# A change to a kernel

A Trainium2 kernel in raw Bass. Each change is traced through the code before it is run; then its result is given, and at the end why.

## The inputs

From the reference program:

~~~python
D_MODEL = 1024
BATCH = 1
SEQ = 512
DEPTH = 1
GRID_W = 64
ATT_HEADS = 8
ATT_KV_HEADS = 2
ATT_HEAD_DIM = 64
ATT_WIDTH = ATT_HEADS * ATT_HEAD_DIM
ATT_KV_WIDTH = ATT_KV_HEADS * ATT_HEAD_DIM
Q_BLOCK = 128
ROPE_THETA = 10000.0
HG_HEADS = 4
HG_DK = 128
HG_DV = 128
HG_WIDTH_K = HG_HEADS * HG_DK
HG_WIDTH_V = HG_HEADS * HG_DV
HG_CHUNK = 64
N_BRANCH = 2
IN_SPLITS = (ATT_WIDTH, ATT_KV_WIDTH, ATT_KV_WIDTH,
             HG_WIDTH_K, HG_WIDTH_K, HG_WIDTH_K, HG_WIDTH_V, HG_WIDTH_V,
             N_BRANCH * D_MODEL)
IN_WIDTH = sum(IN_SPLITS)
PEER_HEADS = 8
PEER_NKEYS = 128
PEER_N_EXPERTS = PEER_NKEYS * PEER_NKEYS
PEER_DKEY = 256
PEER_TOPK = 16
PEER_TOKEN_BLOCK = 128
PLE_DIM = 256
EPS = 1e-6
DEPTH_2 = 2
MIX_A = D_MODEL // 2
RET_HEADS = 4
RET_HEAD_DIM = (D_MODEL - MIX_A) // RET_HEADS
RET_WIDTH = RET_HEADS * RET_HEAD_DIM
IN_COLS = 2 * MIX_A + 4 * RET_WIDTH
CONV_WIDTH = 31
RET_CHUNK = 128
ROPE_BASE = 10000.0
S5_GROUP = 16
S5_STATE = 64
def setup_inputs(seed=0):
    out = dict(first_inputs(seed))
    for name, value in second_inputs(seed + 1).items():
        if name != "x":
            out[name + "_2"] = value
    return out
def setup_inputs(seed=0):
    import zlib
    import numpy as np
    out = dict(_drawn_inputs(seed))
    spreads = {}
    factors = {'norm_mix': 3.305,
     'q_norm': 8.0,
     'k_norm': 8.0,
     'hg_lb_raw': 6.599,
     'hg_out_norm': 11.364,
     'norm_ffn': 20.522,
     'norm_ple': 200.0,
     'conv_b_2': 8.0,
     'cln_g_2': 48.471,
     'cln_b_2': 200.0,
     's5_lam_re_2': 200.0,
     'norm_g_2': 4.999,
     'ada_b_2': 3.746,
     's5_lam_im_2': 64.0,
     's5_log_step_2': 64.0,
     's5_b_re_2': 64.0,
     's5_b_im_2': 64.0,
     's5_c_re_2': 64.0,
     's5_c_im_2': 64.0,
     's5_d_2': 3.492,
     'w_glu_a_2': 3.038,
     'w_glu_b_2': 8.0}
    for name, (base, spread) in spreads.items():
        noise = np.random.default_rng([zlib.crc32(name.encode()), seed]).standard_normal(out[name].shape)
        drawn = base * np.exp(spread * noise) if base else spread * noise
        out[name] = jnp.asarray(drawn.astype(out[name].dtype))
    for name, factor in factors.items():
        out[name] = (out[name] * factor).astype(out[name].dtype)
    return out
~~~

## The kernel

This version passes the check below. Parts that the changes do not touch are left out, as marked.

~~~python
from contextlib import ExitStack
import numpy as np
import concourse.bass as bass
from concourse import mybir
F32 = mybir.dt.float32
U32 = mybir.dt.uint32
ALU = mybir.AluOpType
ACT = mybir.ActivationFunctionType
AX = mybir.AxisListType
P = 128
S = 512
D = 1024
KT = D // P
TT = S // P
EPS = 1e-6
LN_EXP = "natural_log_exp_and_others"
AH, AKV, AD = 8, 2, 64
GH, GD = 4, 128
GC, GB = 64, 16
NCH, NBL = S // GC, GC // GB
PH, PK, PN, PX = 8, 16, 128, 128 * 128
RH = 4
MA = D // 2
CW = 31
FF = 4 * D
SG, SC, SP = 64, 16, 64
ST = 8
# ... lines 28 to 104 left out
        self.eng, self.sem, self.base, self.n = eng, sem, 0, 0
# ... lines 106 to 121 left out
        self.nc, self.dram, self.stages, self.spent = nc, dram, 0, []
# ... lines 123 to 125 left out
    def col(self, name, at=0, n=None):
        a, k = COL_AT[name]
        return self.cols[:, a + at:a + at + (k - at if n is None else n)]
# ... lines 129 to 132 left out
        self.sems, self.core = [], core
# ... lines 134 to 143 left out
    def sb(self, name, shape, dt=F32):
        return self.ctx.enter_context(self.nc.sbuf_tensor(name + self.tag, shape, dt))
    def ps(self, name, shape):
        return self.ctx.enter_context(self.nc.psum_tensor(name + self.tag, shape, F32))
    def sem(self, name):
        self.sems.append(self.nc.alloc_semaphore(name + self.tag))
        return self.sems[-1]
    def block(self):
        return self.ctx.enter_context(self.nc.Block())
def inverse_root(act, rstd, sums, n, eps, step, at):
    act.activation(rstd, sums, ACT.Ln, scale=1.0 / n, bias=eps).then_inc(step, 1)
    act.wait_ge(step, at + 1)
    return act.activation(rstd, rstd, ACT.Exp, scale=-0.5)
class Norm:
    def __init__(self, core, st, gain, sq, ms, landed, name="norm", rstd=None):
        self.core, self.gain, self.sq, self.ms, self.landed = core, gain, sq, ms, landed
        self.rstd = st.sb(name + "_rstd", [P, S])[:, :] if rstd is None else rstd
        self.squared, self.squared2, self.summed, self.logged, self.rooted, self.ready = (
            st.sem(f"{name}_{x}") for x in ("squared", "squared2", "summed", "logged", "rooted", "ready"))
# ... lines 163 to 174 left out
    def vector(self, dve, cols_landed):
        for k in range(1, KT, 2):
            dve.wait_ge(self.landed[k // 2], 16)
            dve.tensor_tensor(self.sq[:, k, :], self.core.xT[:, k, :], self.core.xT[:, k, :], ALU.mult).then_inc(self.squared2, 1)
        dve.wait_ge(cols_landed, 16)
        dve.wait_ge(self.rooted, 1)
        for k in range(KT):
            dve.scalar_tensor_tensor(self.core.hT[:, k, :], self.core.xT[:, k, :], self.gain[:, k:k + 1], self.rstd,
                                     ALU.mult, ALU.mult).then_inc(self.ready, 1)
class Sums:
    def __init__(self, core, st, ms, sq=None):
        self.core, self.ms, self.order = core, ms, range(KT)
        self.sq = st.sb("sums_sq", [P, 2, S]) if sq is None else sq
        self.squared, self.summed, self.logged = (st.sem(x) for x in ("sums_squared", "sums_summed", "sums_logged"))
# ... lines 189 to 198 left out
class Products:
    def __init__(self, core, st, gain, bias=None, out=None):
        self.core, self.gain, self.bias, self.out = core, gain, bias, core.hT if out is None else out
        self.order = range(KT)
        self.ready, self.scaled = st.sem("norm_ready"), st.sem("norm_scaled")
    def scalar(self, act):
        for n, k in enumerate(self.order):
            act.wait_ge(self.scaled, n + 1)
            h = self.out[:, k, :]
            act.activation(h, h, ACT.Identity, bias=self.bias[:, k:k + 1]).then_inc(self.ready, 1)
    def vector(self, dve):
        done = self.ready if self.bias is None else self.scaled
        for k in self.order:
            dve.scalar_tensor_tensor(self.out[:, k, :], self.core.xT[:, k, :], self.gain[:, k:k + 1], self.core.rstd[:, :],
                                     ALU.mult, ALU.mult).then_inc(done, 1)
# ... lines 214 to 218 left out
class Feed:
    def __init__(self, core, st, made, through, chunks, following):
        self.core, self.made, self.through, self.chunks, self.following = core, made, through, chunks, following
        self.ring = st.sb("ring", [P, 2, 2048])
        self.landed = [st.sem("w_landed0"), st.sem("w_landed1")]
        self.first = core.firsts
    def load(self, sp):
        for c in range(1, len(self.chunks)):
            if c >= 3:
                sp.wait_ge(self.made, self.through[c - 2])
            sp.dma_start(self.ring[:, (c - 1) % 2, :], self.chunks[c]).then_inc(self.landed[(c - 1) % 2], 16)
            if c == 2 and self.following is not None:
                sp.wait_ge(self.made, self.through[0])
                fetch_first(self.core, sp, self.following)
    def chunk(self, pe, c, wait):
        if c == 0:
            if wait:
                pe.wait_ge(self.core.first_landed, 16 * self.first)
            return self.core.first[:, :]
        if wait:
            pe.wait_ge(self.landed[(c - 1) % 2], 16 * ((c + 1) // 2))
        return self.ring[:, (c - 1) % 2, :]
def block_of(core, name, i):
    return core.dram[name][i * P:(i + 1) * P, :]
# ... lines 243 to 254 left out
JOB_K, JOB_V, JOB_F, JOB_HQ, JOB_HV, JOB_G, JOB_GATE0, JOB_UA, JOB_GATE1, JOB_UH, JOB_OUT, JOBS = (
    0, 3, 6, 14, 18, 22, 26, 34, 42, 50, 58, 66)
def chunk_of(n):
# ... lines 258 to 261 left out
    first, job = (0, 0) if n < JOB_UA else (19, JOB_GATE1) if n < JOB_UH else (25, JOB_OUT)
    return first + (n - job) // 2, (n - job) % 2
def first_mixer(core, following):
    dram = core.dram
    n = 2 * GH
    W = NCH * NBL
    with Stage(core) as st:
        other = st.sb("other", [P, KT * 256])
        ring = [core.first, other]
        hq, hg = st.sb("hq", [P, GH, S]), st.sb("hg", [P, GH, S])
        kf, lf = st.sb("kf", [P, 2, GH, S]), st.sb("lf", [P, 2, GH, S])
# ... lines 273 to 276 left out
        stat = st.sb("stat", [P, 3, 8])
# ... lines 278 to 296 left out
        rstd = core.rstd[:, :]
        at = sqh.rearrange("p (d t c) -> p d t c", d=2, t=TT)
        ebl = cut(2, 2, NCH)
        acc = st.ps("acc", [P, 2, S])
        bank = st.ps("bank", [P, 6, S])
# ... lines 302 to 312 left out
        (tables, c_landed, c_silu, multiplied, made, taken, added, merged, lb_step, lb_max, lb_exp) = (st.sem(x) for x in (
            "tables", "c_landed", "c_silu", "multiplied", "made", "taken", "added", "merged", "lb_step", "lb_max", "lb_exp"))
        (squared, summed, rooted, inverted, normed, turned, scaled2, rotated, v_turned, v_ready, forgot, kept, logged) = (st.sem(x) for x in (
            "squared", "summed", "rooted", "inverted", "normed", "turned", "scaled2", "rotated", "v_turned", "v_ready", "forgot", "kept", "logged"))
        (scored, unit_step, maxed, expd, scaled, transposed, copied, mixed, out_done) = (st.sem(x) for x in (
            "scored", "unit_step", "maxed", "expd", "scaled", "transposed", "copied", "mixed", "out_done"))
# ... lines 319 to 350 left out
        def _(pool):
            w = dram["ada_w"]
            pool.dma_start(c_row[:, :], dram["c_row"][:, :].partition_broadcast(P)).then_inc(c_landed, 16)
            pool.wait_ge(x_landed[KT // 2 - 1], 16)
            for m in range(N_ADA):
                if m >= 4:
                    pool.wait_ge(multiplied, m - 3)
                pool.dma_start(ada[:, m % 4, :], w[m // 2 * P:(m // 2 + 1) * P, m % 2 * D:(m % 2 + 1) * D]).then_inc(ada_landed[m % 4], 16)
# ... lines 359 to 365 stand in the diff
            c = x if d == 0 else NCH - 1 - x
            return c, GC * (c % 2)
        @block.tensor
        def _(pe):
# ... lines 370 to 444 left out
            def mix(j):
                pe.wait_ge(copied, 8 * j + 8)
                if j:
                    pe.wait_ge(out_done, 2 * j)
                for b in range(TT):
                    for a in range(2):
                        last = pe.matmul(bank[64 * a:64 * a + 64, 4 + a, :], v[:, b, 64 * a:64 * a + 64], probT[:, b, a, :],
                                         start=(b == 0), stop=(b == TT - 1))
                last.then_inc(mixed, 1)
            pe.wait_ge(rotated, 5)
            pe.wait_ge(v_ready, 1)
            for i in range(16):
                if i:
                    pe.wait_ge(expd, 2 * i)
                for u in (2 * i, 2 * i + 1):
                    j, a, t = place(u)
                    pe.matmul(bank[:, u % 2, :], qk[64 * a:64 * a + 64, 1 + j, t * P:(t + 1) * P], qk[64 * a:64 * a + 64, 0, :],
# ... lines 462 to 472 stand in the diff
            mix(3)
# ... lines 474 to 495 left out
            def key_values(h, lo, hi):
                if lo == 0:
                    pe.wait_ge(kdT_ready, 2 * h + 2)
                    if h == 0:
                        pe.wait_ge(out_done, 7)
                    else:
                        pe.wait_ge(state_new, 14 * h)
                else:
                    pe.wait_ge(state_new, 14 * h + 2 * lo)
                for x in range(lo, hi):
                    for d in range(2):
                        c, r_ = chunk(d, x)
                        last = pe.matmul(pst[:, c % 2, x % 4, :], kdT[r_:r_ + GC, d, c // 2, :], hv[r_:r_ + GC, c // 2, h * P:(h + 1) * P],
                                         start=True, stop=True, skip_group_check=True)
                last.then_inc(kv_made, 1)
# ... lines 511 to 536 left out
            filler(3)
            for h in range(GH):
# ... lines 539 to 546 stand in the diff
                across(h, 1, 5)
                filler(1)
# ... lines 549 to 552 left out
            pe.wait_ge(y_ready, GH)
# ... lines 554 to 562 left out
        def _(act):
# ... lines 564 to 587 left out
            act.activation(v, bank[:, 5, :].rearrange("p (t c) -> p t c", t=TT), ACT.Copy).then_inc(v_ready, 1)
            take_square(5, 4)
            root(3)
            root(4)
            for i in range(n):
# ... lines 593 to 601 stand in the diff
                if j:
                    act.wait_ge(mixed, j)
                act.activation(probT[:, :, a, t * P:(t + 1) * P], bank[:, 2 + u % 2, :].rearrange("p (b q) -> p b q", b=TT),
                               ACT.Copy).then_inc(copied, 1)
            def out(x):
                j, a = divmod(x, 2)
                act.wait_ge(mixed, j + 1)
                act.activation(ya[64 * a:64 * a + 64, j, :], bank[64 * a:64 * a + 64, 4 + a, :], ACT.Copy).then_inc(out_done, 1)
            def take_later(x):
# ... lines 611 to 615 left out
                elif x < JOB_GATE0:
                    take(x, hg[:, x - JOB_G, :]).then_inc(taken, 1)
                else:
                    take(x, mg[:, x - JOB_GATE0, :]).then_inc(taken, 1)
            act.preload_act_table_set(LN_EXP)
            for u in range(32):
                act.wait_ge(maxed, u + 1)
                if u >= 4:
                    act.wait_ge(transposed, u - 3)
# ... lines 625 to 630 stand in the diff
                    copy(u - 3)
                    copy(u - 2)
# ... lines 633 to 709 left out
        def _(dve):
# ... lines 711 to 724 left out
            def modulate(count):
                for _ in range(count):
                    m = rows_left.pop(0)
                    if m == 0:
                        dve.wait_ge(c_silu, 1)
                    dve.wait_ge(ada_landed[m % 4], 16 * (m // 4 + 1))
                    dve.scalar_tensor_tensor(ada[:, m % 4, :], ada[:, m % 4, :], 1.0, c_row[:, :], ALU.mult, ALU.mult,
                                             accum_out=core.mod[:, m:m + 1]).then_inc(multiplied, 1)
# ... lines 733 to 758 left out
            def forget(i):
                d, h = divmod(i, GH)
                dve.wait_ge(taken, JOB_F + i + 1)
                dve.tensor_scalar(lf[:, d, h, :], kf[:, d, h, :], r[:, 5, i:i + 1], r[:, 4, i:i + 1], ALU.mult, ALU.add).then_inc(forgot, 1)
                dve.wait_ge(forgot, i + 1)
                dve.tensor_scalar(kf[:, d, h, :], lf[:, d, h, :], -1.0, 1.0, ALU.mult, ALU.add).then_inc(kept, 1)
            for i in range(n):
                forget(i)
                modulate(3)
            step = Steps(dve, unit_step)
            def scale(u):
# ... lines 770 to 785 stand in the diff
                    dve.wait_ge(out_done, 8)
                    dve.wait_ge(logged, 2)
# ... lines 788 to 840 left out
            def states(h, lo, hi):
                dve.wait_ge(kv_made, 2 * h + (1 if lo == 0 else 2))
                for x in range(lo, hi):
                    for d in range(2):
                        c, _ = chunk(d, x)
                        if x == 0:
                            if h:
                                dve.wait_ge(o_done, h)
                            dve.tensor_copy(state[:, d, 0, :], pst[:, c % 2, 0, :]).then_inc(state_new, 1)
                        else:
                            dve.wait_ge(state_new, 14 * h + 2 * (x - 1) + d + 1)
                            dve.scalar_tensor_tensor(state[:, d, x, :], state[:, d, x - 1, :], ebl[:, h % 2, d, c:c + 1],
                                                     pst[:, c % 2, x % 4, :], ALU.mult, ALU.add).then_inc(state_new, 1)
# ... lines 854 to 859 left out
            def up(x):
# ... lines 861 to 866 left out
                else:
# ... lines 868 to 872 left out
                    dve.tensor_tensor(y, acc[:, x % 2, :], y, ALU.mult).then_inc(added, 1)
                    dve.wait_ge(added, KT + k + 1)
# ... lines 875 to 877 left out
            dve.memset(atb[:, :, :], 0.0).then_inc(zeroed, 1)
# ... lines 879 to 897 stand in the diff
                    gates_two(h + 1)
# ... lines 899 to 913 left out
def modulation_ends(core, dve, done):
# ... lines 915 to 917 left out
    scale = mod[:, :].rearrange("p (n c k) -> p n c k", c=3, k=KT)[:, :, 1, :]
    gain = core.gain[:, :].rearrange("p (n k) -> p n k", k=KT)
# ... lines 920 to 924 left out
RING, EARLY, GRP, AHEAD = 11, 10, 4, 2
# ... lines 926 to 931 left out
        s, before = queue.pop(0)
# ... lines 933 to 936 left out
def groups(unit):
    if unit <= LAST_PROJECT:
        return [(s, 2) for s in range(0, PK, 2)]
    if unit < UNITS - 1:
        return [(s, GRP) for s in range(0, PK, GRP)]
# ... lines 942 to 948 stand in the diff
        sc, rest = st.sb("sc", [P, 2, 2, PN]), st.sb("rest", [P, 2, PN])
        v, ixf = st.sb("v", [P, 2, PK]), st.sb("ixf", [P, 2, PK])
        ix = st.sb("ix", [P, 2, PK], U32)
        hit = st.sb("hit", [P, 2, PK, PK])
# ... lines 953 to 962 left out
        ring = [core.first[:, :], pair[:, EARLY, :]]
        slot = slots()
        diag = st.sb("diag", [P, RING, P])
        a, ge, wt = (st.sb(n, [P, PK]) for n in ("a", "ge", "wt"))
        acc = st.ps("acc", [P, 2, S])
        pt = st.ps("pt", [P, S])
        ps = st.ps("ps", [P, 2, PN])
# ... lines 970 to 975 stand in the diff
        (tables, made, taken, transposed, copied, scored, sc_ready, keyed, v_step, picked, summing, expd, dotted, gelu_done, wt_ready,
         diag_ready, used, tile_out, back, added, normed, first_made, first_taken, squared, summed, logged) = (st.sem(n) for n in (
             "tables", "made", "taken", "transposed", "copied", "scored", "sc_ready", "keyed", "v_step", "picked", "summing", "expd",
             "dotted", "gelu_done", "wt_ready", "diag_ready", "used", "tile_out", "back", "added",
# ... lines 980 to 986 left out
        def _(sp):
            sp.dma_start(keys[:, :, :], core.dram["sub_keys"].rearrange("p (h n) -> p h n", n=PN)).then_inc(tables, 16)
            sp.dma_start(iota[:, :], core.const("iota16")).then_inc(tables, 16)
            sp.dma_start(ring[1], w[P:2 * P, :]).then_inc(w_landed[1], 16)
# ... lines 991 to 997 stand in the diff
            for n in range(UNITS * PK):
                unit, s = divmod(n, PK)
# ... lines 1000 to 1002 left out
                if before == -1:
                    pool.wait_ge(made, 2 * PH)
# ... lines 1005 to 1011 left out
        def _(pe):
# ... lines 1013 to 1056 left out
            def turn_back(t):
                for n in range(2):
                    pe.wait_ge(tile_out, 2 * t + n + 1)
                    if t:
                        pe.wait_ge(added, 2 * t - 1 + n)
# ... lines 1062 to 1067 stand in the diff
                    for k in range(4 * n, 4 * n + 4):
                        last = pe.matmul(pt[:, t * P:(t + 1) * P], core.mats["ones"][:, :], h_tm[:, t, k * P:(k + 1) * P],
                                         start=(k == 0), stop=(k == KT - 1))
                last.then_inc(summed, 1)
# ... lines 1072 to 1084 left out
            for unit in range(UNITS):
# ... lines 1086 to 1093 left out
                for s0, size in groups(unit):
                    for s in range(s0, s0 + size):
                        n = unit * PK + s
                        first = h == 0 and s == 0
# ... lines 1098 to 1106 left out
                    end = s0 + size
                    if unit <= LAST_PROJECT and end in (4, 8):
                        project(unit + 4, end // 4 - 1)
                    if end == 12 and unit + AHEAD + 1 < UNITS:
                        score(unit + AHEAD + 1)
                    if end == 12 and unit == 0:
# ... lines 1113 to 1119 stand in the diff
            sum_squares(3)
        @block.scalar
        def _(act):
            def project(i):
                act.wait_ge(made, i + 1)
                act.activation(qT[:, i, :], acc[:, i % 2, :], ACT.Copy).then_inc(taken, 1)
# ... lines 1126 to 1130 left out
            def tokens(t):
                for half in range(2):
                    act.wait_ge(transposed, 2 * t + half + 1)
                    act.activation(h_tm[:, t, half * 512:(half + 1) * 512], pt[:, :], ACT.Copy).then_inc(copied, 1)
            def exponentials(unit):
                act.wait_ge(summing, unit + 1)
                act.activation(ex[:, :], ex[:, :], ACT.Exp, accum_out=tot[:, 0:1]).then_inc(expd, 1)
            def square(t):
                for n in range(2):
# ... lines 1140 to 1145 stand in the diff
                for half in range(2):
                    part = slice(half * 512, (half + 1) * 512)
                    act.activation(y_tm[:, t, part], po[:, t % 2, part], ACT.Copy).then_inc(tile_out, 1)
            for i in range(2):
                act.wait_ge(first_made, i + 1)
                act.activation(qT[:, i, 0:P], acc[:, i, 0:P], ACT.Copy).then_inc(first_taken, 1)
# ... lines 1152 to 1163 left out
            for unit in range(UNITS):
# ... lines 1165 to 1168 left out
                for s0, size in groups(unit):
# ... lines 1170 to 1174 left out
                    for s in range(size):
# ... lines 1176 to 1178 left out
                        act.activation(diag[:, at, :], ident[:, :], ACT.Copy,
                                       scale=wt[:, s0 + s:s0 + s + 1]).then_inc(diag_ready, 1)
                    end = s0 + size
                    if end == 4 and unit and place(unit - 1)[1] == PH - 1:
# ... lines 1183 to 1188 stand in the diff
                        score(unit + AHEAD + 1)
                    if end == PK and unit == 0:
                        tokens(1)
                    if end == 4 and unit in (LAST_PROJECT + 2, LAST_PROJECT + 3):
                        tokens(unit - LAST_PROJECT)
            square(2)
            out(UNITS - 1)
# ... lines 1196 to 1202 stand in the diff
            def best16(rows, top, where):
                for values, _, i in rows:
# ... lines 1205 to 1222 left out
            def pick_experts(unit):
# ... lines 1224 to 1231 left out
                step(dve.tensor_tensor(hit[:, :, :, :], hit[:, :, :, :], ixf[:, :, :].unsqueeze(2).to_broadcast([P, 2, PK, PK]), ALU.mult))
                step(dve.tensor_reduce(name[:, :, :], hit[:, :, :, :], AX.X, ALU.add))
                dve.scalar_tensor_tensor(idx[:, unit % (AHEAD + 1), :], name[:, 0, :], float(PN), name[:, 1, :],
                                         ALU.mult, ALU.add).then_inc(picked, 1)
# ... lines 1236 to 1241 stand in the diff
                    x = core.xT[:, 4 * n:4 * n + 4, t * P:(t + 1) * P]
                    dve.tensor_tensor(x, acc[:, n, :].rearrange("p (k s) -> p k s", k=4), x, ALU.add).then_inc(added, 1)
            for some in (slice(0, P), slice(P, S)):
                for k in range(KT):
                    dve.scalar_tensor_tensor(core.hT[:, k, some], core.xT[:, k, some], gain[:, k:k + 1], core.rstd[:, some],
                                             ALU.mult, ALU.mult).then_inc(normed, 1)
# ... lines 1248 to 1252 left out
            for unit in range(UNITS):
# ... lines 1254 to 1256 left out
                for s0, size in groups(unit):
# ... lines 1258 to 1266 left out
                    dve.tensor_tensor(wt[:, s0:s0 + size], ge[:, s0:s0 + size], weight[:, unit % (AHEAD + 1), s0:s0 + size],
                                      ALU.mult).then_inc(wt_ready, 1)
# ... lines 1269 to 1274 stand in the diff
                        if end == 4:
                            pick_keys(unit + AHEAD)
                        if end == 12:
                            pick_experts(unit + AHEAD)
# ... lines 1279 to 1328 stand in the diff
            for k in (KT - 2, KT - 1):
                act.wait_ge(added, k + 1)
                sums.square(act, k)
# ... lines 1332 to 1343 stand in the diff
    def __init__(self, core, st, feed, made):
        self.core, self.feed, self.made = core, feed, made
        self.sums = st.sb("weight_sums", [P, 2, 4, 512])
        self.ready = st.sem("sums_ready")
    def add(self, dve, c):
        if c >= 3:
            dve.wait_ge(self.made, self.feed.through[c - 2])
# ... lines 1351 to 1364 left out
    def sum(self, c, i):
        return lambda k: self.sums[:, c % 2, i - 1, k * P:(k + 1) * P]
LOW, HIGH = slice(0, S // 2), slice(S // 2, S)
def quarter(pe, out, weight, tokens, start):
    for k in range(4):
        last = pe.matmul(out, weight(k), tokens(k), start=(start and k == 0), stop=(k == 3), skip_group_check=True)
    return last
class Pairs:
    def __init__(self, core, st, feed, made, bank, h, th, u, v):
        self.feed, self.made, self.bank, self.h, self.th, self.u, self.v = feed, made, bank, h, th, u, v
        self.halves = Halves(core, st, feed, made)
        self.px, self.py = st.sb("px", [P, 2, S // 2]), st.sb("py", [P, 2, S // 2])
# ... lines 1377 to 1382 left out
    def first(self, pe, ready=None):
# ... lines 1384 to 1444 left out
def feed_forward_halves(core, layer, following):
    N1, HT = FF // P, FF // P // 2
    with Stage(core) as st:
# ... lines 1448 to 1453 left out
        bank = st.ps("bank", [P, 7, S])
        products = modulated(core, st, 2 * layer + 1)
        sums = Sums(core, st, st.ps("ms", [P, S])[:, :], sq=sq)
        sums.order = [0, 4, 1, 5, 2, 6, 3, 7]
        made, last_made, z_copied, v_step, a_ready, added = (
            st.sem(n) for n in ("made", "last_made", "z_copied", "v_step", "a_ready", "added"))
        chunks = [block_of(core, f"w_fc1_{layer}", i) for i in range(HT)] + [block_of(core, f"w_fc2_{layer}", i) for i in range(16)]
        feed = Feed(core, st, made, [n + 1 for n in range(32)], chunks, following)
        pairs = Pairs(core, st, feed, made, bank, core.hT, th, u1, v1)
        halves, px, py, x_made, y_made, x_copied, y_copied = (
            pairs.halves, pairs.px, pairs.py, pairs.x_made, pairs.y_made, pairs.x_copied, pairs.y_copied)
# ... lines 1465 to 1469 left out
        def _(pe):
# ... lines 1471 to 1474 left out
            for j in range(4):
# ... lines 1476 to 1478 left out
                for kk in range(4):
# ... lines 1480 to 1494 left out
                    first = quarter(pe, x[:, HIGH], halves.sum(n, 2), lambda k: t[:, 1, at + k, :], False)
# ... lines 1496 to 1596 left out
        bank = st.ps("bank", [P, 4, S])
        acc = st.ps("acc", [P, 3, S])
        products = modulated(core, st, 2 * layer + 1)
        sq = th[:, :, :, :].rearrange("p i k s -> p (i k s)")[:, 0:2 * S].rearrange("p (b s) -> p b s", b=2)
        sums = Sums(core, st, st.ps("ms", [P, S])[:, :], sq=sq)
        made, squared, added, v_step = (st.sem(n) for n in ("made", "squared", "added", "v_step"))
        chunks = [block_of(core, f"w_fc1_{layer}", i) for i in range(HT)] + [block_of(core, f"w_fc2_{layer}", i) for i in range(2 * KT)]
        feed = Feed(core, st, made, [n + 1 for n in range(len(chunks))], chunks, following)
# ... lines 1605 to 1689 left out
        gate, lift = st.sb("gate", [P, 2, S]), st.sb("lift", [P, 2, S])
        bank = st.ps("bank", [P, 4, S])
        sums = Sums(core, st, st.ps("ms", [P, S])[:, :])
        made, gated, mixed, added, v_step = (st.sem(n) for n in ("made", "gated", "mixed", "added", "v_step"))
        feed = Feed(core, st, made, [c + 1 for c in range(KT)], [block_of(core, "w_glu", i) for i in range(KT)], following)
# ... lines 1695 to 1767 left out
        mu, rstd, rh = (st.sb(n, [P, S]) for n in ("mu", "rstd", "rh"))
        acc = st.ps("acc", [P, 3, S])
# ... lines 1770 to 1776 left out
        products = modulated(core, st, 0)
        sums = Sums(core, st, pstat[:, :], sq=sq)
        feed = Feed(core, st, made, [2 * c + 2 for c in range(16)], [block_of(core, "w2", i) for i in range(16)], following)
# ... lines 1780 to 1825 left out
            def mix(u):
                h, m = divmod(u, TT)
                pe.wait_ge(weighted, u + 1)
                if m == 0 and h >= 2:
                    pe.wait_ge(r_done, h - 1)
                pe.matmul(po[:, h % 2, :], v[:, m, h * P:(h + 1) * P], w[:, u % 4, :], start=(m == 0),
                          stop=(m == TT - 1)).then_inc(mixed, 1)
# ... lines 1833 to 2041 left out
def reduced(dve, step, x, turns, exact=True):
# ... lines 2043 to 2055 left out
    dram = core.dram
# ... lines 2057 to 2069 left out
    k_landed, v_step, ready, done, tabled, a_step, sined, prepared = (st.sem(n) for n in (
        "k_landed", "powers_step", "powers_ready", "powers_done", "tabled", "a_step", "sined", "prepared"))
# ... lines 2072 to 2090 left out
        for sem in written:
# ... lines 2092 to 2120 left out
        act.activation(cos, cos, ACT.Sin, scale=-1.0, bias=quarter[:, 0:1]).then_inc(sined, 1)
# ... lines 2122 to 2125 left out
        step = step_of[0]
# ... lines 2127 to 2192 left out
        step = step_of[0]
# ... lines 2194 to 2208 left out
        for name, power, with_, first, second in (("tp", pb, b, ALU.add, ALU.subtract), ("w2", pc, cc, ALU.subtract, ALU.add)):
# ... lines 2210 to 2218 left out
def s5(core):
    with Stage(core) as st:
# ... lines 2221 to 2230 left out
        bank = st.ps("bank", [P, 8, 512])
# ... lines 2232 to 2238 left out
        products = modulated(core, st, 2)
        products.order = order
# ... lines 2241 to 2374 left out
        def _(act):
# ... lines 2376 to 2387 left out
            def own_weights(i, part):
# ... lines 2389 to 2391 left out
                dst = dm[:, i % 3, :, 4 * part * SC:4 * (part + 1) * SC].rearrange("p g (t c) -> p t g c", t=4)
# ... lines 2393 to 2400 left out
            for n in range(8):
                kk, part = divmod(n, 2)
                act.wait_ge(put, n + 1)
                dst = h2[:, 8 * kk:8 * kk + 8, 4 * part * SC:4 * (part + 1) * SC].rearrange("p g (t c) -> p t g c", t=4)
# ... lines 2405 to 2418 left out
            for n in range(0, 8, 2):
                for par in range(2):
                    dst, src = rows_back(n, par)
# ... lines 2422 to 2424 left out
        def _(dve):
# ... lines 2426 to 2473 left out
            for n in range(1, 8, 2):
                for par in range(2):
                    dst, src = rows_back(n, par)
                    dve.wait_ge(back, n + 1)
                    dve.tensor_copy(dst, src).then_inc(back_copied[1], 1)
def final_norm(core, out):
    with Stage(core) as st:
        products = Products(core, st, core.col("norm_f"), out=core.xT)
# ... lines 2482 to 2492 left out
def lay_out_more(f, d):
# ... lines 2494 to 2497 left out
    gate, proj = by_chunks(f["ple_gate"][0], 256), by_chunks(f["ple_proj"][0], D)
# ... lines 2499 to 2502 left out
    val, gate = w[:, 0:MA], w[:, MA:2 * MA]
# ... lines 2504 to 2518 left out
def build(nc, dram, out):
    core = Core(nc, dram)
    with ExitStack() as ctx:
        def sb(name, shape):
            return ctx.enter_context(nc.sbuf_tensor(name, shape, F32))
        core.xT = sb("xT", [P, KT, S])
        core.hT = sb("hT", [P, KT, S])
        core.cols = sb("cols", [P, N_COLS])
        core.mats = {n: sb(n, [P, P]) for n in ("ident", "ones", "ones64", "rot_att")}
        core.eps = sb("eps", [P, 1])
        core.rstd = sb("rstd", [P, S])
        core.first = sb("first", [P, 2048])
        core.scratch = nc.dram_tensor("s5_tables", (ROUNDS * P, N_TABLE), F32).ap()
# ... lines 2532 to 2539 stand in the diff
        glu_halves(core, block_of(core, "w_fc1_1", 0))
# ... lines 2541 to 2582 left out
def kernel(**inputs):
# ... lines 2584 to 2587 left out
    dram = {n: nc.dram_tensor("in_" + n, v.shape, F32, kind="ExternalInput").ap() for n, v in arrays.items()}
# ... lines 2589 to 2593 left out
~~~

## The check

Each version is built for the chip and then run in the instruction-level simulator with its race detector on. The run must end, and the outputs must be finite and agree with the reference within bounds. A version can fail by a data race, a semaphore race, a deadlock, NaN or inf, wrong values, a read of memory that it has not written, or a refusal by the build. The simulator fills memory that was never written with NaN and refuses most reads of bytes that still belong to an earlier tile. The race detector takes semaphore waits and drains, with what follows from them, as order. Queue order serves between TensorE's matmuls and transposes, except in the row-tile case below; on another engine it does not order a compute instruction's write after an earlier compute instruction's read, whatever the distance. It also counts as data races, when nothing orders them, two engines on one PSUM bank and 32-partition quadrant, reads included; two matmuls from different row tiles of one tiling mode into one bank and quadrant; and two Pool instructions in which different Q7 cores both read or both write the same 16 partitions, the cores being counted from each operand's start partition. A wait on an engine's compute instruction covers its earlier compute instructions. Most reads of SBUF or PSUM bytes last written under another tensor's name are refused, padding included.

## Change 1, to the kernel above

~~~diff
--- before.py
+++ after.py
@@ -359,7 +359,7 @@
         def place(u):
             return u // 8, u % 2, u // 2 % 4
         def beside(i):
-            return JOB_HV + i - i // 4 - 1 if i % 4 else None
+            return None if i in (5, 9, 13, 15) else JOB_HV + i - sum(i > x for x in (5, 9, 13))
         def rows(d, i):
             return (0, GB * (i + 1)) if d == 0 else (GB * i, GC)
         def chunk(d, x):
@@ -462,11 +462,11 @@
                               start=True, stop=True).then_inc(scored, 1)
                 if beside(i) is not None:
                     job(beside(i))
-                if i >= 5 and i % 4 == 1:
-                    mix(i // 4 - 1)
                 if i:
                     transposes(2 * i - 2)
                     transposes(2 * i - 1)
+                if i >= 5 and i % 4 == 1:
+                    mix(i // 4 - 1)
             transposes(30)
             transposes(31)
             job(JOB_GATE0 + 4)
@@ -539,8 +539,8 @@
                 turn_keys(h)
                 filler(1 if h < 2 else 0)
                 score(h)
+                key_values(h, 0, 4)
                 filler(1)
-                key_values(h, 0, 4)
                 inside(h)
                 filler(1 if h < 2 else 0)
                 key_values(h, 4, NCH - 1)
@@ -593,9 +593,6 @@
                 take(JOB_F + i, kf[:, i // GH, i % GH, :], ACT.Sigmoid).then_inc(taken, 1)
             for h in range(GH):
                 take(JOB_HQ + h, hq[:, h, :], ACT.Silu).then_inc(taken, 1)
-            for d in range(2):
-                act.wait_ge(kept, GH * (d + 1))
-                act.activation(lf[:, d, :, :], lf[:, d, :, :], ACT.Ln).then_inc(logged, 1)
             def copy(u):
                 j, a, t = place(u)
                 act.wait_ge(transposed, u + 1)
@@ -625,6 +622,9 @@
                 act.activation(prob[:, u % 4, :], bank[:, u % 2, :], ACT.Exp, bias=stat[:, 0, u % 8:u % 8 + 1],
                                scale=AD ** -0.5, accum_out=stat[:, 1, u % 8:u % 8 + 1]).then_inc(expd, 1)
                 i = u // 2
+                if u in (3, 5):
+                    act.wait_ge(kept, GH * (u // 2))
+                    act.activation(lf[:, u // 2 - 1, :, :], lf[:, u // 2 - 1, :, :], ACT.Ln).then_inc(logged, 1)
                 if u % 2 and beside(i) is not None:
                     take_later(beside(i))
                 if u % 2 and i:
@@ -770,16 +770,17 @@
                 dve.wait_ge(expd, u + 1)
                 step(dve.reciprocal(stat[:, 2, u % 8:u % 8 + 1], stat[:, 1, u % 8:u % 8 + 1]))
                 dve.tensor_scalar(prob[:, u % 4, :], prob[:, u % 4, :], stat[:, 2, u % 8:u % 8 + 1], None, ALU.mult).then_inc(scaled, 1)
-            for u in range(32):
-                dve.wait_ge(scored, u + 1)
-                if u >= 8:
-                    dve.wait_ge(scaled, u - 7)
-                step(dve.tensor_reduce(stat[:, 0, u % 8:u % 8 + 1], bank[:, u % 2, :], AX.X, ALU.max))
-                dve.tensor_scalar(stat[:, 0, u % 8:u % 8 + 1], stat[:, 0, u % 8:u % 8 + 1], -AD ** -0.5, None, ALU.mult).then_inc(maxed, 1)
-                if u >= 1:
-                    scale(u - 1)
-                modulate(1 + u % 2)
-            scale(31)
+            for i in range(16):
+                for u in (2 * i, 2 * i + 1):
+                    dve.wait_ge(scored, u + 1)
+                    if u >= 8:
+                        dve.wait_ge(scaled, u - 7)
+                    step(dve.tensor_reduce(stat[:, 0, u % 8:u % 8 + 1], bank[:, u % 2, :], AX.X, ALU.max))
+                    dve.tensor_scalar(stat[:, 0, u % 8:u % 8 + 1], stat[:, 0, u % 8:u % 8 + 1], -AD ** -0.5, None, ALU.mult).then_inc(maxed, 1)
+                modulate(1)
+                scale(2 * i)
+                scale(2 * i + 1)
+                modulate(2)
             step = Steps(dve, h_step)
             def gates_one(h):
                 if h == 0:
@@ -879,19 +880,18 @@
             dve.memset(kk[:, :, :, :, :], 0.0).then_inc(zeroed, 1)
             dve.wait_ge(zeroed, 2)
             gates_one(0)
-            modulate(4)
+            modulate(2)
             gates_two(0)
             for h in range(GH):
                 mask(h)
+                states(h, 0, 4)
                 if h < 2:
                     up(ups.pop(0))
                 if h + 1 < GH:
                     gates_one(h + 1)
                 if h < 2:
                     up(ups.pop(0))
-                states(h, 0, 4)
-                if h < 2:
-                    modulate(4)
+                    modulate(5)
                     up(ups.pop(0))
                 states(h, 4, NCH - 1)
                 if h + 1 < GH:
@@ -942,7 +942,7 @@
     return [(0, 4), (4, 4), (8, 4), (12, 2), (14, 1), (15, 1)]
 def peer(core, following):
     with Stage(core) as st:
-        qT = st.sb("qT", [P, 2 * PH, S])
+        qT = core.qT
         keys = st.sb("keys", [P, 2 * PH, PN])
         h_tm = st.sb("h_tm", [P, TT, D])
         iota = st.sb("iota", [P, PK])
@@ -970,6 +970,15 @@
         po = st.ps("po", [P, 2, D])
         y_tm = core.hT[:, :, :].rearrange("p k s -> p (k s)").rearrange("p (t d) -> p t d", t=TT)
         gain = core.col("norm_ffn")
+        H = S // 2
+        hp = h_tm[:, 0:2, :].rearrange("p t d -> p (t d)").rearrange("p (k s) -> p k s", k=KT)
+        w_proj = core.hT[:, 0:4, :].rearrange("p k s -> p (k s)")
+        pT = core.hT[:, 4:6, :]
+        proj_landed, gate_landed, rooted, lift_normed, lift_made, lift_taken, lifted, lift_step = (st.sem(n) for n in (
+            "proj_landed", "gate_landed", "rooted", "lift_normed", "lift_made", "lift_taken", "lifted", "lift_step"))
+        FIRST_LIFT = 2 * PH + 5
+        def shut(n):
+            return qT[:, 14 + n % 2, 0:H]
         fetched = core.firsts
         w_landed = [st.sem(f"w_landed{s}") for s in range(2)]
         pair_landed = [st.sem(f"pair_landed{s}") for s in range(RING)]
@@ -991,7 +1000,15 @@
             for c in range(2, PH):
                 sp.wait_ge(made, 2 * c - 2)
                 sp.dma_start(ring[c % 2], w[c * P:(c + 1) * P, :]).then_inc(w_landed[c % 2], 16)
-            sp.wait_ge(made, 2 * PH - 2)
+            sp.wait_ge(made, 2 * PH)
+            sp.wait_ge(back, 4)
+            sp.dma_start(core.first[:, :], block_of(core, "w_ple", 0)).then_inc(gate_landed, 16)
+            sp.dma_start(w_proj, block_of(core, "w_ple", 1)).then_inc(proj_landed, 16)
+            sp.dma_start(pT, core.dram["pT"].rearrange("p (k s) -> p k s", k=2)).then_inc(proj_landed, 16)
+            for c in range(1, KT // 2):
+                sp.wait_ge(lift_made, 4 * c - 1)
+                sp.dma_start(core.first[:, :], block_of(core, "w_ple", c + 1)).then_inc(gate_landed, 16)
+            sp.wait_ge(lift_made, 2 * KT - 1)
             fetch_first(core, sp, following)
         @block.gpsimd
         def _(pool):
@@ -1062,6 +1079,27 @@
                     for k in range(4 * n, 4 * n + 4):
                         last = pe.transpose(acc[:, n, k % 4 * P:(k % 4 + 1) * P], y_tm[:, t, k * P:(k + 1) * P], ident[:, :])
                     last.then_inc(back, 1)
+            def gate(n):
+                if n == 0:
+                    pe.wait_ge(added, 4)
+                else:
+                    pe.wait_ge(lift_taken, 2 * n - 1)
+                if n % 2 == 0:
+                    pe.wait_ge(gate_landed, 16 * (n // 2 + 1))
+                for k in range(KT):
+                    if n == 0:
+                        pe.wait_ge(lift_normed, k + 1)
+                    last = pe.matmul(acc[:, 0, 0:H], ring[0][:, k * 256 + n % 2 * P:k * 256 + (n % 2 + 1) * P], hp[:, k, :],
+                                     start=(k == 0), stop=(k == KT - 1))
+                last.then_inc(lift_made, 1)
+            def lift(n):
+                if n == 0:
+                    pe.wait_ge(proj_landed, 32)
+                else:
+                    pe.wait_ge(lift_taken, 2 * n)
+                for k in range(2):
+                    last = pe.matmul(acc[:, 1, :], w_proj[:, k * D + n * P:k * D + (n + 1) * P], pT[:, k, :], start=(k == 0), stop=(k == 1))
+                last.then_inc(lift_made, 1)
             def sum_squares(t):
                 for n in range(2):
                     pe.wait_ge(squared, 2 * t + n + 1)
@@ -1113,7 +1151,12 @@
                         tokens(1)
                     if end == PK and unit in (LAST_PROJECT + 1, LAST_PROJECT + 2):
                         tokens(unit - LAST_PROJECT + 1)
+                    if 0 <= unit - FIRST_LIFT < KT and end == 4:
+                        gate(unit - FIRST_LIFT)
+                    if 0 <= unit - FIRST_LIFT < KT and end == 8:
+                        lift(unit - FIRST_LIFT)
                     if end == 8 and unit == UNITS - 1:
+                        pe.wait_ge(lift_taken, 2 * KT)
                         turn_back(2)
             sum_squares(2)
             turn_back(3)
@@ -1140,6 +1183,13 @@
                     act.wait_ge(added, 2 * t + n + 1)
                     act.activation(h_tm[:, t, n * 512:(n + 1) * 512].rearrange("p (k s) -> p k s", k=4),
                                    core.xT[:, 4 * n:4 * n + 4, t * P:(t + 1) * P], ACT.Square).then_inc(squared, 1)
+            def lift(n):
+                act.wait_ge(lift_made, 2 * n + 1)
+                if n >= 2:
+                    act.wait_ge(lifted, n - 1)
+                act.activation(shut(n), acc[:, 0, 0:H], ACT.Exp, scale=-1.0).then_inc(lift_taken, 1)
+                act.wait_ge(lift_made, 2 * n + 2)
+                act.activation(qT[:, n, :], acc[:, 1, :], ACT.Copy).then_inc(lift_taken, 1)
             def out(unit):
                 t = place(unit)[0]
                 act.wait_ge(used, (unit + 1) * PK)
@@ -1183,6 +1233,12 @@
                         out(unit - 1)
                     if end == 12 and unit <= LAST_PROJECT:
                         project(unit + 4)
+                    if end == 12 and unit == 2 * PH + 4:
+                        act.preload_act_table_set(LN_EXP)
+                        act.wait_ge(summed, 2)
+                        inverse_root(act, core.rstd[:, 0:H], pt[:, 0:H], D, core.eps[:, 0:1], logged, 0).then_inc(rooted, 1)
+                    if end == 12 and 0 <= unit - FIRST_LIFT < KT:
+                        lift(unit - FIRST_LIFT)
                     if end == 12 and unit + AHEAD < UNITS:
                         exponentials(unit + AHEAD)
                     if end == PK and unit + AHEAD + 1 < UNITS:
@@ -1196,7 +1252,7 @@
             act.preload_act_table_set(LN_EXP)
             square(3)
             act.wait_ge(summed, TT)
-            inverse_root(act, core.rstd[:, :], pt[:, :], D, core.eps[:, 0:1], logged, 0)
+            inverse_root(act, core.rstd[:, H:], pt[:, H:], D, core.eps[:, 0:1], logged, 1)
         @block.vector
         def _(dve):
             step = Steps(dve, v_step)
@@ -1236,6 +1292,22 @@
                 dve.wait_ge(expd, unit + 1)
                 step(dve.reciprocal(tot[:, 1:2], tot[:, 0:1]))
                 step(dve.tensor_scalar(weight[:, unit % (AHEAD + 1), :], ex[:, :], tot[:, 1:2], None, ALU.mult))
+            def lift_norm():
+                plain = core.col("norm_ple")
+                dve.wait_ge(rooted, 1)
+                for k in range(KT):
+                    dve.scalar_tensor_tensor(hp[:, k, :], core.xT[:, k, 0:H], plain[:, k:k + 1], core.rstd[:, 0:H],
+                                             ALU.mult, ALU.mult).then_inc(lift_normed, 1)
+            def lift(n):
+                e, x = shut(n), core.xT[:, n, 0:H]
+                dve.wait_ge(lift_taken, 2 * n + 2)
+                dve.tensor_scalar(e, e, 1.0, None, ALU.add).then_inc(lift_step, 1)
+                dve.wait_ge(lift_step, 3 * n + 1)
+                dve.reciprocal(e, e).then_inc(lift_step, 1)
+                dve.wait_ge(lift_step, 3 * n + 2)
+                dve.tensor_tensor(e, e, qT[:, n, 0:H], ALU.mult).then_inc(lift_step, 1)
+                dve.wait_ge(lift_step, 3 * n + 3)
+                dve.tensor_tensor(x, x, e, ALU.add).then_inc(lifted, 1)
             def add_back(t):
                 for n in range(2):
                     dve.wait_ge(back, 2 * t + n + 1)
@@ -1269,6 +1341,10 @@
                     end = s0 + size
                     if unit in (2 * PH + 1, 2 * PH + 2) and end == 4:
                         add_back(unit - 2 * PH - 1)
+                    if unit == 2 * PH + 4 and end == PK:
+                        lift_norm()
+                    if 0 <= unit - FIRST_LIFT < KT and end == PK:
+                        lift(unit - FIRST_LIFT)
                     if unit == UNITS - 1 and end == 12:
                         add_back(2)
                     if unit + AHEAD < UNITS:
@@ -1279,50 +1355,40 @@
             add_back(3)
 def ple(core):
     with Stage(core) as st:
-        products = Products(core, st, core.col("norm_ple"))
-        pT = st.sb("pT", [P, 2, S])
-        gate, proj = st.sb("gate", [P, KT, S]), st.sb("proj", [P, KT, S])
+        H = S // 2
+        some = slice(H, S)
+        proj = core.qT
+        gate = st.sb("gate", [P, KT, H])
         acc = st.ps("acc", [P, 3, S])
         sums = Sums(core, st, st.ps("ms", [P, S])[:, :])
-        p_landed, made, taken, gated, added = (st.sem(n) for n in ("p_landed", "made", "taken", "gated", "added"))
-        jobs = [("gate", 0), ("gate", 1)] + [("proj", j) for j in range(KT)] + [("gate", j) for j in range(2, KT)]
-        feed = Feed(core, st, made, [2, 10, 12, 14, 16], [block_of(core, "w_ple", i) for i in range(5)], block_of(core, "w2", 0))
-        gate_job = [n for n, (kind, _) in enumerate(jobs) if kind == "gate"]
+        normed, made, taken, gated, added = (st.sem(n) for n in ("normed", "made", "taken", "gated", "added"))
+        feed = Feed(core, st, made, [2, 4, 6, 8], [block_of(core, "w_ple", i) for i in (0, 2, 3, 4)], block_of(core, "w2", 0))
         block = st.block()
         @block.sync
         def _(sp):
-            sp.dma_start(pT[:, :, :], core.dram["pT"].rearrange("p (k s) -> p k s", k=2)).then_inc(p_landed, 16)
             feed.load(sp)
         @block.tensor
         def _(pe):
-            for n, (kind, j) in enumerate(jobs):
-                if n >= 3:
-                    pe.wait_ge(taken, n - 2)
-                if kind == "proj":
+            for j in range(KT):
+                if j >= 3:
+                    pe.wait_ge(taken, j - 2)
+                w = feed.chunk(pe, j // 2, j % 2 == 0)
+                for k in range(KT):
                     if j == 0:
-                        pe.wait_ge(p_landed, 16)
-                    w = feed.chunk(pe, 1, j == 0)
-                    for k in range(2):
-                        last = pe.matmul(acc[:, n % 3, :], w[:, k * D + j * P:k * D + (j + 1) * P], pT[:, k, :], start=(k == 0), stop=(k == 1))
-                else:
-                    w = feed.chunk(pe, j // 2 + (j > 1), j % 2 == 0)
-                    for k in range(KT):
-                        if j == 0:
-                            pe.wait_ge(products.ready, k + 1)
-                        last = pe.matmul(acc[:, n % 3, :], w[:, k * 256 + j % 2 * P:k * 256 + (j % 2 + 1) * P], core.hT[:, k, :],
-                                         start=(k == 0), stop=(k == KT - 1))
+                        pe.wait_ge(normed, k + 1)
+                    last = pe.matmul(acc[:, j % 3, 0:H], w[:, k * 256 + j % 2 * P:k * 256 + (j % 2 + 1) * P], core.hT[:, k, some],
+                                     start=(k == 0), stop=(k == KT - 1))
                 last.then_inc(made, 1)
-                if kind == "gate" and j >= 2:
+                if j >= 2:
                     sums.add(pe, j - 2)
             sums.add(pe, KT - 2)
             sums.add(pe, KT - 1)
         @block.scalar
         def _(act):
-            for n, (kind, j) in enumerate(jobs):
-                act.wait_ge(made, n + 1)
-                dst, func = (proj, ACT.Copy) if kind == "proj" else (gate, ACT.Sigmoid)
-                act.activation(dst[:, j, :], acc[:, n % 3, :], func).then_inc(taken, 1)
-                if kind == "gate" and j >= 2:
+            for j in range(KT):
+                act.wait_ge(made, j + 1)
+                act.activation(gate[:, j, :], acc[:, j % 3, 0:H], ACT.Sigmoid).then_inc(taken, 1)
+                if j >= 2:
                     act.wait_ge(added, j - 1)
                     sums.square(act, j - 2)
             act.preload_act_table_set(LN_EXP)
@@ -1332,12 +1398,15 @@
             sums.root(act)
         @block.vector
         def _(dve):
-            products.vector(dve)
+            gain = core.col("norm_ple")
+            for k in range(KT):
+                dve.scalar_tensor_tensor(core.hT[:, k, some], core.xT[:, k, some], gain[:, k:k + 1], core.rstd[:, some],
+                                         ALU.mult, ALU.mult).then_inc(normed, 1)
             for j in range(KT):
-                dve.wait_ge(taken, max(gate_job[j], 2 + j) + 1)
-                dve.tensor_tensor(gate[:, j, :], gate[:, j, :], proj[:, j, :], ALU.mult).then_inc(gated, 1)
+                dve.wait_ge(taken, j + 1)
+                dve.tensor_tensor(gate[:, j, :], gate[:, j, :], proj[:, j, some], ALU.mult).then_inc(gated, 1)
                 dve.wait_ge(gated, j + 1)
-                dve.tensor_tensor(core.xT[:, j, :], core.xT[:, j, :], gate[:, j, :], ALU.add).then_inc(added, 1)
+                dve.tensor_tensor(core.xT[:, j, some], core.xT[:, j, some], gate[:, j, :], ALU.add).then_inc(added, 1)
 def gate_col(which):
     return 3 * KT * which + 2 * KT
 class Halves:
@@ -2532,8 +2601,9 @@
         core.first_landed, core.firsts = nc.alloc_semaphore("first_landed"), 0
         core.mod, core.gain = sb("mod", [P, 12 * KT]), sb("gain", [P, 4 * KT])
         first_mixer(core, block_of(core, "w_peer", 0))
-        peer(core, block_of(core, "w_ple", 0))
-        ple(core)
+        with nc.sbuf_tensor("qT", [P, 2 * PH, S], F32) as core.qT:
+            peer(core, block_of(core, "w_ple", 0))
+            ple(core)
         second_mixer0(core, block_of(core, "w_fc1_0", 0))
         feed_forward_first(core, 0, block_of(core, "w_glu", 0), s5_tables)
         s5(core)
~~~

### Trace

1. The hunks in order.
 - `beside(i)`: job numbers for the 16 score steps.
 - PE: `mix` moves behind `transposes`; `key_values(h, 0, 4)` moves before a filler.
 - ACT: both `Ln` calls on `lf` move into the unit loop at u = 3 and 5.
 - DVE: units go in pairs; `modulate` counts change; `states(h, 0, 4)` moves up.
 - `peer`: `qT` becomes `core.qT`. New aliases are `hp` (h_tm 0:2), `w_proj` and `pT` (hT), and `shut` (qT 14, 15), with eight new semaphores. The PLE step for tokens 0:256 runs in units 20 to 28, in acc banks 0 and 1.
 - `ple`: only tokens 256:512 remain, with 4 chunks.
 - `build`: `qT` spans both stages.

2. `beside`. i = 0..4 give 18..22, i = 6, 7, 8 give 23..25, i = 10, 11, 12 give 26..28, and i = 14 gives 29. That is twelve jobs in order, and `job(JOB_GATE0 + 4)` = 30 follows. PE and ACT use the same function, so the sequence closes.

3. Does pairing deadlock? At i, DVE does both maxima, then `scale(2i)` and `scale(2i+1)`, which need expd 2i+1 and 2i+2. ACT's exp at u waits for `transposed` u-3. For u = 2i+1 that is 2i-2, covering transposes up to 2i-3, which PE issues at i-1. PE at i waits expd 2i, and `transposes(2i-2)` uses the scale from i-1. No cycle.
 For `stat`, DVE at u waits scaled u-7 before reusing slot u%8, so the slot is free. `mix(j)` at i = 4j+5 needs copied 8j+8; ACT's step i-1 copies through 2i-3 = 8j+7, enough.

4. `Ln`: u = 3 waits kept 4 and takes lf 0; u = 5 waits kept 8 and takes lf 1. All `forget` calls precede the DVE unit loop, and `dve.wait_ge(logged, 2)` remains later. This closes.

5. `modulate`: after the forget loop the old total is 48+4+8 = 60; the new one is 16*3+2+10 = 60. Equal.
 `states(h, 0, 4)` now precedes two `up` calls. Its `kv_made` comes directly after `score(h)`, which `mask(h)` needs anyway. The producer of `o_done` is in left-out lines, so that one wait is not fully traced.

6. `lift` on ACT writes `qT[:, n, :]` while scores are still being issued. Is a live query overwritten? The body of `place` in `peer` is left out. Projections 0..3 precede and `project(unit + 4)` runs one per unit, so `score(unit + 3)` can be fed only if two tiles alternate per head. A head-major tile would ask at unit 0 for slots 6 and 7, not yet made.
 With alternation, score(24) at unit 21 uses head 4, slots 8 and 9, while lift(0) writes slot 0. At n = 7, unit 28, score(31) uses slots 14 and 15 and lift writes slot 7. `shut` uses columns 0:256 of slots 14 and 15, whose tiles 0 and 1 are finished. PE's earlier reads are covered by ACT's wait on `lift_made`. It closes.

7. `hp` reuses h_tm 0:2 as 8*256 = 2048 floats. DVE waits `rooted`; ACT waited `summed` 2, behind PE's reads of the squares. `squared` followed `added` 4, so DVE's read of xT is ordered after its own adds too. Closed.

8. Loads. `back` 4 ends PE's reads of y_tm 0 and 1, exactly hT 0:4, so `w_proj` is free. `pT` in hT 4:6 is y_tm 2, written only by the late `out(30)`; ACT has by then waited for lift_made 16. `core.first` reloads wait lift_made 3, 7, 11 and the fetch 15: gates 1, 3, 5 and 7. Weights are blocks 0, 2, 3, 4, and proj_landed reaches 32. Closed.

9. Banks. `gate(0)` waits added 4; `gate(n)` waits lift_taken 2n-1 and `lift(n)` waits 2n, so each acc bank has been read. `turn_back(2)` waits 16. The final `inverse_root` uses logged base 1, so it waits for 2, right after the first call's 1. ACT reads pt 0:256 before any later `squared`, which PE's next sum waits for. Closed.

10. `shut`: ACT at n >= 2 waits lifted n-1, so update n-2 is done. The DVE chain waits lift_step 3n+1, 3n+2 and 3n+3. lift(7) ends at unit 28, before the squares of tiles 2 and 3. Closed.

11. What values pass? The old gate was `ACT.Sigmoid`. The new one is `act.activation(shut(n), acc[:, 0, 0:H], ACT.Exp, scale=-1.0)` with no maximum subtracted and no clamp, stored as float32, then `+ 1.0` and `reciprocal`. Float32 exp exceeds its range for an argument above about 88.7.
 The argument is minus the gate product of `hp` = xT * gain * rstd, whose rows have unit mean square before the gain. The inputs multiply `norm_ple` by 200. If the drawn gain is near one and the weights are near 1/sqrt(1024), the product has a deviation near 200, and about a third of the 256*1024 entries lie below -88.7. The drawn values are not printed; with so many entries, a deviation above about 20 suffices.

12. Is that infinity harmless? 1 + inf = inf, its reciprocal is 0, and 0 * proj = 0, which agrees with a saturated sigmoid. The outputs may stay finite. The infinity still exists in `qT[:, 14 + n % 2, 0:H]`, and the check counts an inf on the way. The Trainium skill's page on ScalarE activation tables describes a high-saturation cubic for large inputs and a special result for infinite ones; it gives no clamp of exp to a finite value.

13. `ple`: through [2, 4, 6, 8]; chunk 3 waits made 4, so slot 0 is free, and its landing wait is 32. acc has three slots and `taken` j-2. `proj[:, j, some]` was written by lift under the same tensor name. rstd's upper half comes from the second root. The remaining sigmoid there is safe. Closed.

14. Ordering, aliases and counts close as far as the printed lines show, apart from the hidden `o_done` producer. The fault met first is the unguarded `Exp` in `lift`, at the first gate after `FIRST_LIFT` = 21. It depends on data rather than schedule, and the 200-fold gain makes it probable. The forecast is an infinity on the way; the chance of passing rests on smaller drawn values, or on the intermediate inf being tolerated.

Verdict before the run: it produces NaN or inf (chance of passing: 40 in 100).

### Result

The version produced NaN or inf.

~~~text
NonfiniteError: dt.float32@acc_2_set:[[1024, 128], [1, 256]]_acted has 10841 nonfinite elements, 33.0841064453125%
~~~

## Trying a fix

Step 11 found it. The pattern [[1024, 128], [1, 256]] on acc_2 is `acc[:, 0, 0:H]` read by the `Exp` of ACT's `lift`; 10841 of its 32768 results, 33.08 percent, overflow. The argument needs a bound, which DVE can apply before the exponential.

~~~diff
--- before.py
+++ after.py
@@ -978,4 +978,5 @@
             "proj_landed", "gate_landed", "rooted", "lift_normed", "lift_made", "lift_taken", "lifted", "lift_step"))
         FIRST_LIFT = 2 * PH + 5
+        lift_held = st.sem("lift_held")
         def shut(n):
             return qT[:, 14 + n % 2, 0:H]
@@ -1185,8 +1186,6 @@
                                    core.xT[:, 4 * n:4 * n + 4, t * P:(t + 1) * P], ACT.Square).then_inc(squared, 1)
             def lift(n):
-                act.wait_ge(lift_made, 2 * n + 1)
-                if n >= 2:
-                    act.wait_ge(lifted, n - 1)
-                act.activation(shut(n), acc[:, 0, 0:H], ACT.Exp, scale=-1.0).then_inc(lift_taken, 1)
+                act.wait_ge(lift_held, n + 1)
+                act.activation(shut(n), shut(n), ACT.Exp, scale=-1.0).then_inc(lift_taken, 1)
                 act.wait_ge(lift_made, 2 * n + 2)
                 act.activation(qT[:, n, :], acc[:, 1, :], ACT.Copy).then_inc(lift_taken, 1)
@@ -1299,4 +1298,9 @@
                     dve.scalar_tensor_tensor(hp[:, k, :], core.xT[:, k, 0:H], plain[:, k:k + 1], core.rstd[:, 0:H],
                                              ALU.mult, ALU.mult).then_inc(lift_normed, 1)
+            def hold(n):
+                dve.wait_ge(lift_made, 2 * n + 1)
+                if n >= 2:
+                    dve.wait_ge(lifted, n - 1)
+                dve.tensor_scalar(shut(n), acc[:, 0, 0:H], -80.0, None, ALU.max).then_inc(lift_held, 1)
             def lift(n):
                 e, x = shut(n), core.xT[:, n, 0:H]
@@ -1344,4 +1348,6 @@
                     if unit == 2 * PH + 4 and end == PK:
                         lift_norm()
+                    if 0 <= unit - FIRST_LIFT < KT and end == 8:
+                        hold(unit - FIRST_LIFT)
                     if 0 <= unit - FIRST_LIFT < KT and end == PK:
                         lift(unit - FIRST_LIFT)
~~~

The exponential's argument is now at most 80, so it stays near 5.5e34 and its reciprocal stays finite; the gate error is negligible. DVE waits for the gate and for the last use of `shut(n)`, and ACT waits for the clamp before `lift_taken` frees the bank. `gate(n)` is issued at end 4, before DVE's end 8, so no cycle appears. The risk is a second fault that the infinity hid in the moved schedule. Chance of passing: 77 in 100.

The patched version passed the check.

The run confirms that a lower bound of -80 on the gate product removes the nonfinite values, and that `hold` closes no cycle and races with nothing; it was not run on a chip. This cures the fault. The clamp gives up ACT's direct read of `acc[:, 0, 0:H]`: one more DVE instruction stands between `gate(n)` and `Exp`, so ACT waits for DVE there. The printed sigmoid in `ple` needs no such bound.

## Why change 1 failed

The rule is float32 range: exp(-g) overflows once g is below about -88.7, and a nonfinite result on the way is refused even where `+ 1.0` and `reciprocal` would turn it into the gate's limit, 0. Before the change `ACT.Sigmoid`, bounded by 0 and 1, protected this gate. The Trainium skill's ScalarE page speaks of clamping out-of-range inputs; whether a chip's result would be harmed is unclear, as it was not run.

The trace in hindsight. The forecast was right, and step 11 decided it: its "about a third" agrees with the count, which bears out the assumed deviation near 200, marked there as resting on values not printed. Step 12's doubt, whether an infinity that later becomes 0 is tolerated, is settled: the simulator reports it at the activation.

Recounted and sound: twelve jobs in step 2, the 60 rows given to `modulate` after the forget loop in step 5, the 3, 7, 11 and 15 of step 8. Step 5 rested on the left-out `mask` body and `o_done` producer, and step 6 on inferring `place` in `peer`. The passing run of the patched version shows no race or deadlock there.

To carry over. When a sigmoid is rewritten as exp(-x), add one, reciprocal, check the range of x from the input scales: float32 exp overflows past about 88.7, and the check refuses the infinity even where the next steps would turn it into 0.
